# A change to a kernel

A Trainium2 kernel in Tile for eight cores. Each change is traced through the code before it is run; then its result is given, and at the end why.

## The inputs

From the reference program:

~~~python
D_MODEL = 1024
BATCH = 1
SEQ = 1024
DEPTH = 1
POOL_GROUPS = 4
POOL_WINDOWS = (2, 4, 8, 16)
POOL_GROUP_W = 128
POOL_W = POOL_GROUPS * POOL_GROUP_W
POOL_OUT_GROUP_W = D_MODEL // POOL_GROUPS
ATTN_HEADS = 16
HEAD_DIM = 64
ATTN_W = ATTN_HEADS * HEAD_DIM
Q_BLOCK = 128
N_BRANCH = 2
IN_W = POOL_W + 3 * ATTN_W + ATTN_HEADS + N_BRANCH * D_MODEL
PEER_HEADS = 8
N_KEYS = 128
N_EXPERTS = N_KEYS * N_KEYS
PEER_HALF = 128
PEER_KEY_DIM = 2 * PEER_HALF
PEER_TOPK = 16
TOK_CHUNK = 128
N_MOD = 6
EPS = 1e-6
NEG_INF = -1e30
kernel_name = "hybrid_pool_fox_peer_adaln_block"
_drawn_inputs = setup_float32
def setup_float32(seed: int = 0) -> dict:
    key = jax.random.key(0)
    ks = jax.random.split(key, 20)
    nrm = jax.random.normal
    d = D_MODEL
    x = nrm(ks[0], (BATCH, SEQ, d), jnp.float32)
    c = nrm(ks[1], (BATCH, d), jnp.float32)
    w_mod = nrm(ks[2], (DEPTH, d, N_MOD * d), jnp.float32) * (0.5 * d ** -0.5)
    b_mod = nrm(ks[3], (DEPTH, N_MOD * d), jnp.float32) * 0.02
    norm1_g = 1.0 + 0.02 * nrm(ks[4], (DEPTH, d), jnp.float32)
    w_in = nrm(ks[5], (DEPTH, d, IN_W), jnp.float32) * d ** -0.5
    b_f = jax.random.uniform(ks[6], (DEPTH, ATTN_HEADS), jnp.float32, 1.0, 4.0)
    w_pool = nrm(ks[7], (DEPTH, POOL_GROUPS, POOL_GROUP_W, POOL_OUT_GROUP_W), jnp.float32) * POOL_GROUP_W ** -0.5
    pool_scale = 1.0 + 0.02 * nrm(ks[8], (DEPTH, d), jnp.float32)
    w_out = nrm(ks[9], (DEPTH, d, d), jnp.float32) * d ** -0.5
    norm2_g = 1.0 + 0.02 * nrm(ks[10], (DEPTH, d), jnp.float32)
    peer_w_query = nrm(ks[11], (DEPTH, d, PEER_HEADS * PEER_KEY_DIM), jnp.float32) * d ** -0.5
    peer_sub_keys = nrm(ks[12], (DEPTH, PEER_HEADS, 2, N_KEYS, PEER_HALF), jnp.float32) * PEER_HALF ** -0.5
    peer_u = nrm(ks[13], (DEPTH, N_EXPERTS, d), jnp.float32) * d ** -0.5
    peer_v = nrm(ks[14], (DEPTH, N_EXPERTS, d), jnp.float32) * PEER_HEADS ** -0.5
    final_g = 1.0 + 0.02 * nrm(ks[15], (d,), jnp.float32)
    return {"x": x, "c": c, "w_mod": w_mod, "b_mod": b_mod, "norm1_g": norm1_g,
            "w_in": w_in, "b_f": b_f, "w_pool": w_pool, "pool_scale": pool_scale,
            "w_out": w_out, "norm2_g": norm2_g, "peer_w_query": peer_w_query,
            "peer_sub_keys": peer_sub_keys, "peer_u": peer_u, "peer_v": peer_v,
            "final_g": final_g}
def setup_float32(seed=0):
    import zlib
    import numpy as np
    out = dict(_drawn_inputs(seed))
    spreads = {}
    factors = {'norm1_g': 5.014, 'pool_scale': 19.243, 'norm2_g': 31.448, 'final_g': 7.76}
    for name, (base, spread) in spreads.items():
        noise = np.random.default_rng([zlib.crc32(name.encode()), seed]).standard_normal(out[name].shape)
        drawn = base * np.exp(spread * noise) if base else spread * noise
        out[name] = __import__('jax').numpy.asarray(drawn.astype(out[name].dtype))
    for name, factor in factors.items():
        out[name] = (out[name] * factor).astype(out[name].dtype)
    return out
def setup_inputs():
    return {k: jnp.asarray(v).astype(jnp.bfloat16) for k, v in setup_float32(0).items()}
~~~

## The kernel

This version passes the check below. Parts that the changes do not touch are left out, as marked.

~~~python
import numpy as np
import ml_dtypes
import concourse.bass as bass
from concourse import mybir
from concourse.kernels.custom_comms import mesh
ALL = ("core_a", "core_b", "hbm")
G = [list(range(8))]
F32 = mybir.dt.float32
BF = mybir.dt.bfloat16
U32 = mybir.dt.uint32
AF = mybir.ActivationFunctionType
OP = mybir.AluOpType
AX = mybir.AxisListType
K = 1024
def input_shard_spec():
    return {
        "w_mod": (None, ALL, None),
        "c": (None, ALL),
        "b_f": (None, ALL),
        "w_pool": (None, ("core_a", "core_b"), None, "hbm"),
        "pool_scale": (None, ALL),
        "peer_u": (None, ALL, None),
        "peer_v": (None, ALL, None),
    }
def _tables():
    bf = ml_dtypes.bfloat16
    ident = np.eye(128, dtype=np.float32).astype(bf)
    tri = np.where(np.arange(128)[None, :] <= np.arange(128)[:, None], 0.0, -1e30).astype(bf)
    iota = np.broadcast_to(np.arange(128, dtype=np.float32), (128, 128)).astype(bf)
    ones = np.ones((128, 128), dtype=bf)
    triu = (np.arange(128)[:, None] <= np.arange(128)[None, :]).astype(np.float32).astype(bf)
    cst = np.concatenate([ident, tri, iota, ones, triu], axis=1)
    fsel = np.zeros((128, 1), dtype=np.float32)
    fsel[32] = fsel[96] = -1.0
    band = np.zeros((8, 128, 4, 128), dtype=bf)
    a, b = np.arange(128)[:, None], np.arange(128)[None, :]
    for c in range(8):
        w = 2 ** (c // 2 + 1)
# ... lines 39 to 45 left out
def kernel(tc, ins, outs):
    nc = tc.nc
    V, S, P, T, SY = nc.vector, nc.scalar, nc.gpsimd, nc.tensor, nc.sync
# ... lines 49 to 52 left out
    with tc.sbuf_pool(name="arena", bufs=1) as pool, tc.psum_pool(name="ps", bufs=1) as psp:
        def at(off_k, shape, dt, name, bufs=1):
            return pool.tile(shape, dt, name=name, tag=name, offset=int(off_k * K), bufs=bufs)
        misc = [192 * K]
        def keep(shape, dt, name):
            n = int(np.prod(shape[1:])) * mybir.dt.size(dt)
            o = misc[0]
            misc[0] += (n + 31) // 32 * 32
            return pool.tile(shape, dt, name=name, tag=name, offset=o, bufs=1)
        def psa(shape, dt, name):
            return psp.tile(shape, dt, name=name, tag="a", bufs=4)
        def psb(shape, dt, name):
            return psp.tile(shape, dt, name=name, tag="b", bufs=2)
        pid = nc.partition_id()
        epsT = keep([128, 1], F32, "epsT")
        V.memset(epsT[:], 1e-6)
        cT = keep([128, 1], BF, "cT")
        cst = keep([128, 640], BF, "cst")
        ident, tri, iota = cst[:, 0:128], cst[:, 128:256], cst[:, 256:384]
        ones, triu = cst[:, 384:512], cst[:, 512:640]
        S.dma_start(out=ident, in_=cst_d[:, 0:128])
# ... lines 74 to 77 left out
        wi = ins["w_in"][0].rearrange("(k p) e -> p k e", p=128)
        wz, wn = {}, {}
        wn["v"] = at(112, [128, 8, 130], BF, "wnv")
        wz["v"] = at(104, [128, 8, 130], BF, "wzv")
        for n, nm in enumerate(("q", "k", "u", "ga", "gb")):
            wn[nm] = at(114.25 + 2 * n, [128, 8, 128], BF, "wn" + nm)
            if n < 3:
                wz[nm] = at(106.25 + 2 * n if n < 2 else 152.25, [128, 8, 128], BF, "wz" + nm)
        xa = at(0, [128, 8, 1024], BF, "xa")
        xsrc = ins["x"][0].rearrange("(i p) d -> p i d", p=128)
        def xload(*ii):
            for i in ii:
                SY.dma_start(out=xa[:, i, :], in_=xsrc[:, i, :])
# ... lines 91 to 96 left out
        def vload(t, o, nm, n):
            S.dma_start(out=t[o:o + n, :], in_=ins[nm][0].rearrange("(k p) -> k p", p=128))
# ... lines 99 to 101 left out
        E = mybir.EngineType
        ms = tc.manual_schedule(engines={E.PE, E.Activation, E.DVE, E.Pool})
        ms.__enter__()
        warm = keep([128, 1], F32, "warm")
        S.activation(out=warm[:], in_=epsT[:], func=AF.Sqrt)
        vload(vraw2, 0, "norm2_g", 8)
        vload(vraw2, 16, "pool_scale", 1)
        S.dma_start(out=vraw2[8:16, :], in_=ins["final_g"].rearrange("(k p) -> k p", p=128))
        S.dma_start(out=bfT[:], in_=ins["b_f"][0:1, :].broadcast_to([128, 2]))
# ... lines 111 to 119 left out
            T.matmul(wps[:], lhsT=wzero[:, 0:128], rhs=wzero[:], start=True, stop=True)
        P.memset(lz[:], 0.0)
        V.memset(qz[0][64:128], 0.0)
        V.memset(qz[1][0:64], 0.0)
        def modpart(w, n, nm):
            mps = psa([128, n], F32, "mps" + nm)
            for e in range(n):
                T.matmul(mps[:, e:e + 1], lhsT=w[:, e * 128:(e + 1) * 128], rhs=cT[:], start=True, stop=True)
            msend = keep([128, n], F32, "msend" + nm)
            msi = V.tensor_copy(out=msend[:], in_=mps[:])
            every = at(145 + int(nm), [128, 8, n], F32, "mev" + nm)
            mesh.tile_mesh_allgather_device(tc, every[:], msend[:], "R p f -> S p R f", replica_groups=G)
            return msi, every
        mod = keep([128, 48], F32, "mod")
        vecs = keep([128, 56], F32, "vecs")
        vecs2 = keep([128, 17], F32, "vecs2")
        def modsum(every, e0, n):
            m = mod[:, e0:e0 + n]
            V.tensor_reduce(out=m, in_=every[:].rearrange("p r f -> p f r"), axis=AX.X, op=OP.add)
            V.tensor_tensor(out=m, in0=m, in1=vecs[:, 8 + e0:8 + e0 + n], op=OP.add)
        msi, every1 = modpart(wm, 16, "1")
        P.memset(qz[0][64:65], 1.0)
        P.memset(qz[0][96:97], 1.0)
        P.memset(qz[1][0:1], 1.0)
        P.memset(qz[1][32:33], 1.0)
        sh1, sc1, gt1 = mod[:, 0:8], mod[:, 8:16], mod[:, 16:24]
        sh2, sc2, gt2 = mod[:, 24:32], mod[:, 32:40], mod[:, 40:48]
        fsel = keep([128, 1], F32, "fsel")
        band = at(145, [128, 4, 128], BF, "band")
        wpool = keep([128, 128], BF, "wpool")
        skr = at(56, [128, 16, 128], BF, "skr")
        urs = [pool.tile([128, 1024], BF, name="ur", tag="ur", offset=64 * K, bufs=8) for j in range(8)]
        usrc = ins["peer_u"][0].rearrange("(j p) d -> p j d", p=128)
        def wload(nm, base):
            SY.dma_start(out=wn[nm][:], in_=wi[:, :, bass.ds(base, 128)])
        with tc.issue_after(msi.ins):
            wload("q", pid * 128 + 512)
            wload("k", pid * 128 + 1536)
            xload(4, 5, 6, 7)
            wload("u", (pid // 2) * 128)
            SY.dma_start(out=wm2[:], in_=ins["w_mod"][0, :, 2048:6144])
            SY.dma_start(out=fsel[:], in_=fsel_d[:, :])
            SY.dma_start(out=band[:], in_=band_d[bass.ds(pid, 1), :, :, :].rearrange("o p n f -> (o p) n f"))
            wload("ga", pid * 128 + 3600)
            wload("gb", pid * 128 + 4624)
            SY.dma_start(out=wpool[:], in_=ins["w_pool"][0, 0])
            SY.dma_start(out=cst[:, 128:640], in_=cst_d[:, 128:640])
        def late_loads():
            for t in [skr] + urs:
                V.memset((t[0:1, 0, 0:1] if len(t.shape) == 3 else t[0:1, 0:1]), 0.0)
            SY.dma_start(out=skr[:], in_=ins["peer_sub_keys"][0].rearrange("h s n c -> n (h s) c"))
            for j in range(8):
                SY.dma_start(out=urs[j][:], in_=ins["peer_u"][0, j * 128:(j + 1) * 128, :])
        ss = keep([128, 8], F32, "ss")
        rs_ = keep([128, 8], F32, "rs_")
        rsb = keep([128, 2, 8], BF, "rsb")
        rB = at(28, [128, 1024], F32, "rB")
        hA = at(32, [128, 8, 1024], BF, "hA")
        def xtr(i, e):
            t = (psb if i in (4, 5) else psa)([128, 8, 128], BF, "xps")
            for k in range(8):
                T.transpose(t[:, k, :], xa[:, i, k * 128:(k + 1) * 128], ident)
            (S.copy if e == "S" else V.tensor_copy)(out=hA[:, :, i * 128:(i + 1) * 128], in_=t[:])
        def tr2(t, q, k, src):
            for g in range(2):
                hs = slice(64 * g, 64 * g + 64)
                T.transpose(t[:, g, q, k, :], src[hs, :], ident[hs, hs])
        def xtr2(i0, e0, e1):
            t = psb([128, 2, 2, 8, 64], BF, "xps2")
            for q in range(2):
                for k in range(8):
                    tr2(t, q, k, xa[:, i0 + q, k * 128:(k + 1) * 128])
            for q, e in enumerate((e0, e1)):
                o = hA[:, :, (i0 + q) * 128:(i0 + q + 1) * 128].rearrange("p k (g e) -> p g k e", g=2)
                (S.copy if e == "S" else V.tensor_copy)(out=o, in_=t[:, :, q])
        def jkt():
            return at(184, [128, 1024], BF, "jk", bufs=2)
        def gram(i):
            t = psb([128, 128], F32, "gram")
            for k in range(8):
                h = hA[:, k, i * 128:(i + 1) * 128]
                T.matmul(t[:], lhsT=h, rhs=h, start=(k == 0), stop=(k == 7))
            V.scalar_tensor_tensor(out=jkt()[:, 0:128], in0=t[:], scalar=1.0, in1=ident, op0=OP.mult, op1=OP.mult,
                                   accum_out=ss[:, i:i + 1])
        def square(i, e):
            if e == "S":
                S.activation(out=jkt()[:], in_=xa[:, i, :], func=AF.Square, accum_out=ss[:, i:i + 1])
            else:
                V.scalar_tensor_tensor(out=jkt()[:], in0=xa[:, i, :], scalar=1.0, in1=xa[:, i, :], op0=OP.mult,
                                       op1=OP.mult, accum_out=ss[:, i:i + 1])
        def rstd(hf):
            hs = slice(4 * hf, 4 * hf + 4)
            S.activation(out=rs_[:, hs], in_=ss[:, hs], func=AF.Sqrt, bias=epsT[:], scale=1.0 / 1024)
            V.reciprocal(out=rs_[:, hs], in_=rs_[:, hs])
            V.tensor_copy(out=rsb[:, 0, hs], in_=rs_[:, hs])
            V.tensor_tensor(out=rsb[:, 1, hs], in0=rs_[:, hs], in1=rsb[:, 0, hs], op=OP.subtract)
        def rbc(hf):
            t = psa([128, 512], F32, "rbp")
            for i in range(4):
                for s_ in range(2):
                    T.matmul(t[:, i * 128:(i + 1) * 128],
                             lhsT=rsb[:, s_, 4 * hf + i:4 * hf + i + 1].broadcast_to([128, 128]), rhs=ident,
                             start=(s_ == 0), stop=(s_ == 1))
            S.copy(out=rB[:, hf * 512:(hf + 1) * 512], in_=t[:])
        xtr(0, "V")
        xtr(1, "S")
        vps = psb([128, 74], BF, "vps")
        T.transpose(vps[:, 0:56], vraw[:], ident[0:56, 0:56])
        V.tensor_copy(out=vecs[:], in_=vps[:, 0:56])
        xtr(2, "S")
        gram(0)
        gram(1)
        modsum(every1, 0, 16)
        g1s = keep([128, 8], F32, "g1s")
        V.scalar_tensor_tensor(out=g1s[:], in0=sc1, scalar=1.0, in1=vecs[:, 0:8], op0=OP.add, op1=OP.mult)
        sh1b = keep([128, 2, 8], BF, "sh1b")
        V.tensor_copy(out=sh1b[:, 0], in_=sh1)
        V.tensor_tensor(out=sh1b[:, 1], in0=sh1, in1=sh1b[:, 0], op=OP.subtract)
        def wscale(nm, eng, k0=0, k1=8):
            n = wn[nm].shape[2]
            eng.tensor_tensor(out=wz[nm][:, k0:k1], in0=wn[nm][:, k0:k1],
                              in1=g1s[:, k0:k1].unsqueeze(2).broadcast_to([128, k1 - k0, n]), op=OP.mult)
        def wscale3(nm):
            for k in range(8):
                o, i_, g = wz[nm][:, k], wn[nm][:, k], g1s[:, k:k + 1]
                if k < 4:
                    V.tensor_scalar(out=o, in0=i_, scalar1=g, scalar2=None, op0=OP.mult)
                elif k < 6:
                    S.activation(out=o, in_=i_, func=AF.Copy, scale=g)
            wscale(nm, P, 6, 8)
        wscale3("v")
        vB = keep([128, 130], F32, "vB")
        bqp = keep([128, 3], F32, "bqp")
        def vbias():
            t = psa([128, 130], F32, "vbp")
            for k in range(8):
                for s_ in range(2):
                    T.matmul(t[:], lhsT=sh1b[:, s_, k:k + 1].broadcast_to([128, 128]), rhs=wn["v"][:, k, :],
                             start=(k == 0 and s_ == 0), stop=(k == 7 and s_ == 1))
            V.tensor_copy(out=vB[:], in_=t[:])
            V.tensor_tensor(out=vB[:, 128:130], in0=vB[:, 128:130], in1=bfT[:], op=OP.add)
        def cbias(n, nm, c):
            t = psa([128, 1], F32, "cbp")
            for k in range(8):
                for s_ in range(2):
                    T.matmul(t[:], lhsT=wn[nm][:, k, :], rhs=sh1b[:, s_, k:k + 1],
                             start=(k == 0 and s_ == 0), stop=(k == 7 and s_ == 1))
            V.tensor_scalar(out=bqp[:, n:n + 1], in0=t[:], scalar1=c, scalar2=None, op0=OP.mult)
        ps05 = keep([128, 1], F32, "ps05")
        def zmm(w, hf, name):
            t = psa([128, 512], F32, name)
            for k in range(8):
                T.matmul(t[:], lhsT=w[:, k, 0:128], rhs=hA[:, k, hf * 512:(hf + 1) * 512],
                         start=(k == 0), stop=(k == 7))
            return t
        def tk(ap, hf):
            return ap[:, hf * 512:(hf + 1) * 512]
        pl = at(48, [128, 1024], BF, "pl")
        yaG = at(52, [128, 1024], F32, "yaG")
        tgb = at(149.25, [128, 1024], BF, "tgb")
        zvt = at(176, [128, 8, 130], F32, "zvt")
        zvp = {}
        def zv_mm(i0, n):
            t = psa([128, 3, 130], F32, "zv")
            for i in range(n):
                for k in range(8):
                    T.matmul(t[:, i, :], lhsT=hA[:, k, (i0 + i) * 128:(i0 + i + 1) * 128], rhs=wz["v"][:, k, :],
                             start=(k == 0), stop=(k == 7))
                zvp[i0 + i] = t[:, i, :]
        def zv_out(i0, n):
            for i in range(i0, i0 + n):
                V.scalar_tensor_tensor(out=zvt[:, i, :], in0=zvp[i], scalar=rs_[:, i:i + 1], in1=vB[:],
                                       op0=OP.mult, op1=OP.add)
        def vcopy(hf):
            hs = slice(4 * hf, 4 * hf + 4)
            P.tensor_copy(out=vz[:, hs, :], in_=zvt[:, hs, 0:128])
        def zu_mm(t, tiles):
            for i in tiles:
                for k in range(8):
                    T.matmul(t[:, i % 4, :], lhsT=hA[:, k, i * 128:(i + 1) * 128], rhs=wz["u"][:, k, :],
                             start=(k == 0), stop=(k == 7))
        def zu_hi(hf, t):
            for i in range(4):
                j = 4 * hf + i
                S.activation(out=ut[:, 0, j, :], in_=t[:, i, :], func=AF.Copy, scale=rs_[:, j:j + 1])
        def zu_lo(hf, t):
            for i in range(4):
                j = 4 * hf + i
                V.scalar_tensor_tensor(out=ut[:, 1, j, :], in0=t[:, i, :], scalar=rs_[:, j:j + 1], in1=ut[:, 0, j, :],
                                       op0=OP.mult, op1=OP.subtract)
        zqp = {}
        def zq_mm(hf):
            zqp[hf] = zmm(wz["q"], hf, "zq")
        def zq_out(hf):
            t = zqp[hf]
            z = at(16, [128, 512], F32, "zt", bufs=2)
            V.scalar_tensor_tensor(out=z[:], in0=t[:], scalar=0.125, in1=tk(rB, hf), op0=OP.mult, op1=OP.mult)
            for a in range(2):
                hs = slice(64 * a, 64 * a + 64)
                S.activation(out=tk(qz[a][hs], hf), in_=z[hs], func=AF.Identity, bias=bqp[hs, 0:1])
        def zk(hf):
            t = zmm(wz["k"], hf, "zk")
            V.tensor_tensor(out=tk(kz[0][0:64], hf), in0=t[0:64], in1=tk(rB[0:64], hf), op=OP.mult)
            V.tensor_tensor(out=tk(kz[1][64:128], hf), in0=t[64:128], in1=tk(rB[64:128], hf), op=OP.mult)
        def zqk(hf):
            zq_mm(hf)
            zq_out(hf)
            zk(hf)
        def pooling(hf):
            t = psa([128, 4, 128], F32, "pool")
            for i in range(4 * hf, 4 * hf + 4):
                if i:
                    terms = [(0, i, 0, 128), (1, i, 0, 128), (0, i - 1, 1, 16), (1, i - 1, 1, 16)]
                else:
                    terms = [(0, 0, 2, 128), (0, 0, 3, 128), (1, 0, 2, 128)]
                for n, (s_, ti, b, w) in enumerate(terms):
                    T.matmul(t[:, i % 4, 0:w], lhsT=ut[:, s_, ti, :], rhs=band[:, b, 0:w], start=(n == 0),
                             stop=(n == len(terms) - 1))
            (S.copy if hf else V.tensor_copy)(out=tk(pl, hf), in_=t[:].rearrange("p i t -> p (i t)"))
        fx = keep([128, 2, 8, 2], F32, "fx")
        fe = keep([128, 8, 2], F32, "fe")
        zm = keep([128, 8, 2], F32, "zm")
        fb = keep([128, 2, 2, 8, 2], BF, "fb")
        def forget0():
            zf = zvt[:, :, 128:130]
            V.tensor_scalar(out=zm[:], in0=zf, scalar1=0.0, scalar2=None, op0=OP.min)
            V.scalar_tensor_tensor(out=fe[:], in0=zm[:], scalar=2.0, in1=zf, op0=OP.mult, op1=OP.subtract)
            S.activation(out=fe[:], in_=fe[:], func=AF.Exp)
            S.activation(out=fe[:], in_=fe[:], func=AF.Ln, bias=1.0)
        def forget1():
            V.tensor_tensor(out=fx[:, 0], in0=fe[:], in1=zm[:], op=OP.subtract)
            for a in range(2):
                V.tensor_tensor_scan(out=fx[:, 1, :, a], data0=ones[:, 0:8], data1=fx[:, 0, :, a], initial=0.0,
                                     op0=OP.mult, op1=OP.add)
            V.tensor_tensor(out=fx[:, 1], in0=fx[:, 1], in1=fx[:, 0], op=OP.subtract)
            V.tensor_copy(out=fb[:, 0], in_=fx[:])
            V.tensor_tensor(out=fb[:, 1], in0=fx[:], in1=fb[:, 0], op=OP.subtract)
            for s_ in range(2):
                for a in range(2):
                    c0 = 64 * (1 - a)
                    for c1 in (c0, c0 + 32):
                        V.tensor_copy(out=lz[:, s_, :, :, c1], in_=fb[:, s_, :, :, a])
        fps, fhi = [], at(172, [128, 1024], BF, "fhi")
        def frows_mm():
            fps.append(psb([128, 1024], F32, "fps"))
            for i in range(8):
                for n, (s_, kd) in enumerate(((0, 0), (0, 1), (1, 0), (1, 1))):
                    T.matmul(fps[0][:, i * 128:(i + 1) * 128], lhsT=lz[:, s_, kd, i, :], rhs=(ones if kd else triu),
                             start=(n == 0), stop=(n == 3))
        def frows_hi():
            for hf in range(2):
                S.copy(out=tk(fhi, hf), in_=tk(fps[0], hf))
        def frows_kz():
            for hf in range(2):
                for a in range(2):
                    hs = slice(64 - 64 * a, 128 - 64 * a)
                    V.scalar_tensor_tensor(out=tk(kz[a][hs], hf), in0=tk(fhi[hs], hf), scalar=fsel[hs, 0:1],
                                           in1=tk(fps[0][hs], hf), op0=OP.mult, op1=OP.add)
        def gate_out(n, hf, t):
            z = at(16, [128, 512], F32, "zt", bufs=2)
            V.tensor_tensor(out=z[:], in0=t[:], in1=tk(rB, hf), op=OP.mult)
            c = 1 if n == "ga" else 2
            S.activation(out=tk((yaG if n == "ga" else tgb)[:], hf), in_=z[:], func=AF.Tanh, scale=0.5,
                         bias=bqp[:, c:c + 1])
        def gate(n, hf):
            gate_out(n, hf, zmm(wz[n], hf, "z" + n))
        def yap(hf):
            cs = slice(hf * 512, (hf + 1) * 512)
            t2 = psa([128, 512], F32, "yap")
            T.matmul(t2[:], lhsT=wpool[:], rhs=pl[:, cs], start=True, stop=True)
            t2s = at(141 + 2 * hf, [128, 512], F32, "t2s%d" % hf)
            S.activation(out=t2s[:], in_=t2[:], func=AF.Copy, scale=ps05[:])
            V.scalar_tensor_tensor(out=yaG[:, cs], in0=yaG[:, cs], scalar=1.0, in1=t2s[:], op0=OP.add, op1=OP.mult)
        square(2, "S")
        square(3, "S")
        rstd(0)
        vbias()
        xtr(3, "V")
        zv_mm(0, 3)
        zv_mm(3, 1)
        cbias(0, "q", 0.125)
        wscale3("q")
        zv_out(0, 4)
        vcopy(0)
        zq_mm(0)
        rbc(0)
        wscale3("k")
        square(4, "S")
        zq_out(0)
        square(5, "S")
        square(6, "V")
        zk(0)
        square(7, "S")
        xtr2(4, "V", "V")
        xtr2(6, "S", "S")
        rstd(1)
        wscale("u", P)
        vps2 = psa([128, 18], BF, "vps2")
        T.transpose(vps2[:, 0:17], vraw2[:], ident[0:17, 0:17])
        V.tensor_copy(out=vecs2[:], in_=vps2[:, 0:17])
        V.tensor_scalar(out=ps05[:], in0=vecs2[:, 16:17], scalar1=0.5, scalar2=None, op0=OP.mult)
        zv_mm(4, 3)
        zv_out(4, 3)
        zv_mm(7, 1)
        zv_out(7, 1)
        S.activation(out=warm[:], in_=hA[:, 7, 1023:1024], func=AF.Exp, scale=0.0)
        rbc(1)
        forget0()
        msi2, every2 = modpart(wm2, 32, "2")
        late_loads()
        vcopy(1)
        for n, nm in enumerate(("ga", "gb")):
            wz[nm] = at(2 * n, [128, 8, 128], BF, "wz" + nm)
            wscale(nm, P)
        xT = keep([128, 8, 128], BF, "xT")
        P.tensor_copy(out=xT[:], in_=hA[:, :, bass.ds(pid * 128, 128)])
        forget1()
        zqk(1)
        frows_mm()
        frows_hi()
        S.activation(out=warm[:], in_=warm[:], func=AF.Exp, scale=0.0)
        cbias(1, "ga", 0.5)
        cbias(2, "gb", 0.5)
        frows_kz()
        zu0 = psa([128, 4, 128], F32, "zu")
        zu_mm(zu0, range(4))
        zu_hi(0, zu0)
        wout = at(176, [128, 8, 1024], BF, "wout")
        SY.dma_start(out=wout[:], in_=ins["w_out"][0].rearrange("(k p) e -> p k e", p=128))
        wqs = []
        for c4 in range(4):
            wqs.append(at(80 + 8 * c4, [128, 2, 2048], BF, "wq%d" % c4))
            SY.dma_start(out=wqs[c4][:],
                         in_=ins["peer_w_query"][0, c4 * 256:(c4 + 1) * 256, :].rearrange("(k p) e -> p k e", p=128))
        urs += [at(112 + 2 * j if j < 6 else 48 + 2 * j, [128, 1024], BF, "ur%d" % (j + 8)) for j in range(8)]
        for j in range(8, 16):
            SY.dma_start(out=urs[j][:], in_=usrc[:, j, :])
        ysend = at(50, [128, 8, 128], BF, "ysend")
        units = [(i, a) for i in range(7, -1, -1) for a in range(2)]
        pend, ybs = [], {}
        sps_, st_, p_, ptp_, pt_ = {}, {}, {}, {}, {}
        def s_mm(n):
            i, a = units[n]
            L = (i + 1) * 128
            D = L - 128
            sps = sps_[n] = psb([128, 1024], F32, "sps")
            for o in range(0, D, 512):
                w = min(512, D - o)
                T.matmul(sps[:, o:o + w], lhsT=qz[a][:, D:L], rhs=kz[a][:, o:o + w], start=True, stop=True)
            T.matmul(sps[:, D:L], lhsT=qz[a][:, D:L], rhs=kz[a][:, D:L], start=True, stop=False)
            T.matmul(sps[:, D:L], lhsT=ident, rhs=tri, start=False, stop=True)
        def s_max(n):
            L = (units[n][0] + 1) * 128
            st = st_[n] = pool.tile([128, 4], F32, name="st", tag="st", offset=(174 * K), bufs=6)
            V.tensor_reduce(out=st[:, 0:1], in_=sps_[n][:, 0:L], axis=AX.X, op=OP.max, negate=True)
        def s_exp(n):
            L = (units[n][0] + 1) * 128
            p = p_[n] = at(162.25, [128, 1024], BF, "p", bufs=4)
            S.activation(out=p[:, 0:L], in_=sps_[n][:, 0:L], func=AF.Exp, bias=st_[n][:, 0:1],
                         accum_out=st_[n][:, 1:2])
        def s_norm(n):
            L = (units[n][0] + 1) * 128
            st, p = st_[n], p_[n]
            V.reciprocal(out=st[:, 2:3], in_=st[:, 1:2])
            P.tensor_scalar(out=p[:, 0:L], in0=p[:, 0:L], scalar1=st[:, 2:3], scalar2=0.5, op0=OP.mult, op1=OP.mult)
        def p_tr(n):
            i, a = units[n]
            ptp = psa([128, 8, 128], BF, "ptp")
            for j in range(i + 1):
                T.transpose(ptp[:, j, :], p_[n][:, j * 128:(j + 1) * 128], ident)
            pt = pt_[n] = at(154.25, [128, 8, 128], BF, "pt", bufs=4)
            (V.tensor_copy if a else S.copy)(out=pt[:, 0:i + 1, :], in_=ptp[:, 0:i + 1, :])
        def p_v(n):
            i = units[n][0]
            ybs[i] = psa([128, 128], F32, "ybp")
            for j in range(i + 1):
                for a in range(2):
                    hs = slice(64 * a, 64 * a + 64)
                    T.matmul(ybs[i][hs, :], lhsT=vz[:, j, hs], rhs=pt_[n - 1 + a][:, j, :], start=(j == 0), stop=(j == i))
        def y_out(i):
            cs = slice(i * 128, i * 128 + 128)
            yt = at(151.25, [128, 128], F32, "yt", bufs=2)
            V.scalar_tensor_tensor(out=yt[:], in0=tgb[:, cs], scalar=1.0, in1=ybs[i][:], op0=OP.add, op1=OP.mult)
            P.tensor_tensor(out=ysend[:, i, :], in0=yaG[:, cs], in1=yt[:], op=OP.add)
        gz = {}
        def gate_mm(nm, hf, k0):
            if k0 == 0:
                gz[nm] = psa([128, 512], F32, "z" + nm)
            for k in range(k0, k0 + 2):
                T.matmul(gz[nm][:], lhsT=wz[nm][:, k, 0:128], rhs=hA[:, k, hf * 512:(hf + 1) * 512], start=(k == 0),
                         stop=(k == 7))
            if k0 == 6:
                gate_out(nm, hf, gz[nm])
        zu1 = []
        def zu1_mm(i0):
            if i0 == 0:
                zu1.append(psa([128, 4, 128], F32, "zu"))
            zu_mm(zu1[0], range(4 + i0, 6 + i0))
            if i0 == 2:
                zu_hi(1, zu1[0])
        work = [lambda: zu_lo(0, zu0)] + [lambda i0=i0: zu1_mm(i0) for i0 in (0, 2)]
        work += [lambda: gate_mm("ga", 1, 0), lambda: zu_lo(1, zu1[0])]
        work += [lambda k0=k0: gate_mm("ga", 1, k0) for k0 in range(2, 8, 2)] + [lambda: pooling(1)]
        work += [lambda k0=k0: gate_mm("gb", 1, k0) for k0 in range(0, 8, 2)] + [lambda: yap(1), lambda: pooling(0)]
        work += [lambda nm=nm, k0=k0: gate_mm(nm, 0, k0) for nm in ("ga", "gb") for k0 in range(0, 8, 2)]
        work.append(lambda: yap(0))
        tps = {}
        g2s = keep([128, 8], F32, "g2s")
        def sk_mm():
            tps["sk"] = psb([128, 2, 2, 8, 64], BF, "tps")
            for b in range(16):
                tr2(tps["sk"], b // 8, b % 8, skr[:, b, :])
        def sk_out():
            skT = tps["skT"] = at(128.5, [128, 16, 128], BF, "skT")
            for q in range(2):
                V.tensor_copy(out=skT[:, 8 * q:8 * q + 8, :].rearrange("p b (g e) -> p g b e", g=2), in_=tps["sk"][:, :, q])
        def u_mm(j0, pair=False):
            if pair:
                t = [psa([128, 2, 8, 64], BF, "tpg") for g in range(2)]
            else:
                tb = psb([128, 2, 2, 8, 64], BF, "tpu")
                t = [tb[:, g] for g in range(2)]
            tps[j0] = t
            for q in range(2):
                for k in range(8):
                    for g in range(2):
                        hs = slice(64 * g, 64 * g + 64)
                        T.transpose(t[g][:, q, k, :], urs[j0 + q][hs, k * 128:(k + 1) * 128], ident[hs, hs])
        def u_out(j0, engs, gs=(0, 1)):
            o = UT[:, j0:j0 + 2].rearrange("p q k (g e) -> p g q k e", g=2)
            for g in gs:
                {"S": S.copy, "V": V.tensor_copy}[engs[g]](out=o[:, g], in_=tps[j0][g][:, :])
        def utrans(j0, engs):
            u_mm(j0)
            u_out(j0, engs)
        N = len(units)
        for n in range(N + 6):
# ... lines 557 to 571 left out
            if n == 13:
                modsum(every2, 16, 32)
                V.scalar_tensor_tensor(out=g2s[:], in0=sc2, scalar=1.0, in1=vecs2[:, 0:8], op0=OP.add, op1=OP.mult)
            if n == 16:
                sk_mm()
                S.activation(out=warm[:], in_=p_[N - 1][:, 0:1], func=AF.Sqrt, scale=0.0, bias=epsT[:])
        yrecv = keep([128, 8, 128], BF, "yrecv")
        mesh.tile_mesh_alltoall_device(tc, yrecv[:], ysend[:], replica_groups=G)
        UT = at(0, [128, 16, 8, 128], BF, "UT")
# ... lines 581 to 583 left out
        u_mm(4, True)
        wps = psa([128, 512], F32, "wps2")
        for _ in range(4):
            T.matmul(wps[:], lhsT=ident, rhs=wout[:, 7, 0:512], start=True, stop=True)
# ... lines 588 to 591 left out
        for m in range(8):
            t = psa([128, 128], F32, "prj")
            for r in range(8):
                T.matmul(t[:], lhsT=wout[:, r, m * 128:(m + 1) * 128],
                         rhs=yrecv[:, r, :], start=(r == 0), stop=(r == 7))
            V.scalar_tensor_tensor(out=x1[:, m, :], in0=t[:], scalar=gt1[:, m:m + 1], in1=xT[:, m, :],
                                   op0=OP.mult, op1=OP.add)
            S.activation(out=sq2[:, m, :], in_=x1[:, m, :], func=AF.Square)
            S.activation(out=xg[:, m, :], in_=x1[:, m, :], func=AF.Copy, scale=g2s[:, m:m + 1])
        ssp = psa([128, 128], F32, "n2ss")
        for k in range(8):
            T.matmul(ssp[:], lhsT=ones, rhs=sq2[:, k, :], start=(k == 0), stop=(k == 7))
# ... lines 604 to 607 left out
        rr2 = keep([128, 128], F32, "rr2")
        S.activation(out=rr2[:], in_=ssp[:], func=AF.Sqrt, bias=epsT[:], scale=1.0 / 1024)
        V.reciprocal(out=rr2[:], in_=rr2[:])
        h2T = keep([128, 2, 8, 64], BF, "h2T")
        for kh in range(4):
# ... lines 613 to 615 left out
        for k in range(8):
            o, i_ = h2T[:, :, k, :], xg[:, k, :].rearrange("p (h t) -> p h t", h=2)
            if k < 5:
                S.activation(out=o, in_=i_, func=AF.Identity, bias=sh2[:, k:k + 1])
            else:
                V.tensor_scalar(out=o, in0=i_, scalar1=sh2[:, k:k + 1], scalar2=None, op0=OP.add)
        u_out(8, "VV")
        u_out(6, "SS")
# ... lines 624 to 629 left out
        def qmm(b):
            t = psa([128, 4, 128], F32, "qp")
            for m in range(4):
                hp = b * 4 + m
                for k in range(8):
                    T.matmul(t[:, m, :], lhsT=wqs[k // 2][:, k % 2, hp * 128:(hp + 1) * 128], rhs=h2T[:, :, k, :],
                             start=(k == 0), stop=(k == 7))
            S.copy(out=qpT[:, b * 4:b * 4 + 4, :], in_=t[:])
        def smm(b):
            t = psa([128, 4, 128], F32, "scp")
            for m in range(4):
                hp = b * 4 + m
                T.matmul(t[:, m, :], lhsT=qpT[:, hp, :], rhs=skT[:, hp, :], start=True, stop=True)
            S.copy(out=sc[:, b * 4:b * 4 + 4, :], in_=t[:])
        for b in range(4):
# ... lines 645 to 651 left out
            if b in (1, 2):
                u_out(10 + 2 * b, "VV")
        S.activation(out=warm[:], in_=qpT[:, 15, 0:1], func=AF.Gelu, scale=0.0)
        smm(3)
        ic16 = keep([128, 16, 16], BF, "ic16")
        P.tensor_copy(out=ic16[:], in_=iota[:, 0:16].unsqueeze(2).broadcast_to([128, 16, 16]))
        io8 = at(176, [128, 128, 8], BF, "io8")
        P.tensor_copy(out=io8[:], in_=iota.unsqueeze(2).broadcast_to([128, 128, 8]))
        ms.__exit__(None, None, None)
        Vt = at(32, [128, 16, 1024], BF, "Vt")
        for q in range(4):
# ... lines 663 to 666 left out
        NEG = -3.0e38
# ... lines 668 to 675 left out
        V.tensor_copy(out=ib[:], in_=i16[:])
# ... lines 677 to 685 left out
        V.tensor_tensor(out=cd[:, :, 0:64].rearrange("p h (a b) -> p h a b", a=8),
                        in0=s1[:, :, 0:8].unsqueeze(3).broadcast_to([128, 8, 8, 8]),
                        in1=s2[:, :, 0:8].unsqueeze(2).broadcast_to([128, 8, 8, 8]), op=OP.add)
        V.tensor_tensor(out=cd[:, :, 64:72], in0=s1[:, :, 0:1].broadcast_to([128, 8, 8]), in1=s2[:, :, 8:16], op=OP.add)
        V.tensor_tensor(out=cd[:, :, 72:80], in0=s2[:, :, 0:1].broadcast_to([128, 8, 8]), in1=s1[:, :, 8:16], op=OP.add)
# ... lines 691 to 699 left out
        gm = at(160, [128, 8, 16], F32, "gm")
        V.tensor_tensor(out=gm[:], in0=gv[:], in1=gv[:, :, 0:1].broadcast_to([128, 8, 16]), op=OP.subtract)
        S.activation(out=gm[:], in_=gm[:], func=AF.Exp)
        gs = keep([128, 8], F32, "gs")
        V.tensor_reduce(out=gs[:], in_=gm[:], axis=AX.X, op=OP.add)
        V.reciprocal(out=gs[:], in_=gs[:])
        gb16 = at(166.5, [128, 128], BF, "gb16")
        V.tensor_tensor(out=gb16[:].rearrange("p (h k) -> p h k", h=8), in0=gm[:],
# ... lines 708 to 710 left out
        V.tensor_single_scalar(out=aI[:], in_=gif, scalar=3, op=OP.logical_shift_right)
        bI = at(161, [128, 128], U32, "bI")
        V.tensor_single_scalar(out=bI[:], in_=gif, scalar=7, op=OP.bitwise_and)
        pos = at(161.5, [128, 128], F32, "pos")
        V.tensor_copy(out=pos[:], in_=gif)
        m0 = at(162, [128, 128], F32, "m0")
        V.tensor_scalar(out=m0[:], in0=pos[:], scalar1=64.0, scalar2=None, op0=OP.is_lt)
        m2 = at(162.5, [128, 128], F32, "m2")
        V.tensor_scalar(out=m2[:], in0=pos[:], scalar1=72.0, scalar2=None, op0=OP.is_ge)
        af = at(163, [128, 128], F32, "af")
        V.tensor_tensor(out=af[:], in0=aI[:], in1=m0[:], op=OP.mult)
        t1 = at(163.5, [128, 128], F32, "t1")
        V.scalar_tensor_tensor(out=t1[:], in0=pos[:], scalar=-64.0, in1=m2[:], op0=OP.add, op1=OP.mult)
        ab = at(164, [128, 128], BF, "ab")
        V.tensor_tensor(out=ab[:], in0=af[:], in1=t1[:], op=OP.add)
        bf_ = at(164.25, [128, 128], F32, "bf_")
        V.tensor_tensor(out=bf_[:], in0=bI[:], in1=m0[:], op=OP.mult)
        V.tensor_tensor(out=m0[:], in0=m0[:], in1=m2[:], op=OP.add)
        V.tensor_scalar(out=m0[:], in0=m0[:], scalar1=-1.0, scalar2=1.0, op0=OP.mult, op1=OP.add)
        V.scalar_tensor_tensor(out=t1[:], in0=pos[:], scalar=-56.0, in1=m0[:], op0=OP.add, op1=OP.mult)
        bb = at(164.75, [128, 128], BF, "bb")
        V.tensor_tensor(out=bb[:], in0=bf_[:], in1=t1[:], op=OP.add)
        rank = []
        for s_, rk in ((0, ab), (1, bb)):
# ... lines 735 to 743 left out
            rank.append(iib)
        trp = psa([128, 3, 128], BF, "trp")
        T.transpose(trp[:, 0, :], rank[0][:].rearrange("p h k -> p (h k)"), ident)
        T.transpose(trp[:, 1, :], rank[1][:].rearrange("p h k -> p (h k)"), ident)
        T.transpose(trp[:, 2, :], gb16[:], ident)
        prT = keep([128, 3, 128], BF, "prT")
        V.tensor_copy(out=prT[:], in_=trp[:])
        wrecv = []
        for hf in range(2):
            ws = at(144 + 16 * hf, [128, 128, 64], BF, "ws%d" % hf)
            for t8 in range(8):
                tk0 = hf * 64 + t8 * 8
                def bc(n):
                    return prT[:, n, tk0:tk0 + 8].unsqueeze(1).broadcast_to([128, 128, 8])
# ... lines 758 to 762 left out
                for q2 in range(2):
                    wp = psa([128, 4, 128], F32, "wp")
                    for q in range(4):
                        T.matmul(wp[:, q, :], lhsT=o2[:, :, q2 * 4 + q], rhs=o1[:, :, q2 * 4 + q], start=True, stop=True)
# ... lines 767 to 773 left out
        for hf in range(2):
            for j in range(16):
                t = psb([128, 8, 64], F32, "g1")
                for k in range(8):
                    T.matmul(t[:], lhsT=UT[:, j, k, :], rhs=hall[:, :, hf, k, :],
                             start=(k == 0), stop=(k == 7))
                S.activation(out=act[:, j, hf], in_=t[:], func=AF.Gelu)
        fg = vecs2[:, 8:16]
        def bk(ap, n):
            return ap.unsqueeze(2).broadcast_to([128, 8, n])
        for hf in range(2):
# ... lines 785 to 787 left out
        def gemm2(pi, hooks={}):
            hf, o, n = pieces[pi]
            rs = at((176, 184, 188, 190)[pi], [128, 8, 8, n], BF, "rs%d" % pi)
            for m in range(8):
                if m in hooks:
                    hooks[m]()
                t = psa([128, 8, n], F32, "g2")
                for j in range(16):
                    T.matmul(t[:], lhsT=Vt[:, j, m * 128:(m + 1) * 128], rhs=act[:, j, hf, :, o:o + n],
# ... lines 797 to 802 left out
        def final(pi, ro):
# ... lines 804 to 812 left out
            def f0():
                if pi < len(pieces) - 1:
                    V.tensor_reduce(out=x2[:], in_=ro[:].rearrange("p r m t -> p m t r"), axis=AX.X, op=OP.add)
                    acc = x2
                else:
                    acc = psa([128, 8, n], F32, "rsum")
                    for r in range(8):
                        T.matmul(acc[:], lhsT=ident, rhs=ro[:, r], start=(r == 0), stop=(r == 7))
                V.tensor_tensor(out=x2[:], in0=acc[:], in1=bk(gt2, n), op=OP.mult)
                V.tensor_tensor(out=x2[:], in0=x2[:], in1=x1[:, :, t0:t0 + n], op=OP.add)
                S.activation(out=sq[:], in_=x2[:], func=AF.Square)
                V.tensor_tensor(out=xf[:], in0=x2[:], in1=bk(fg, n), op=OP.mult)
            def f1():
# ... lines 826 to 829 left out
                for m in range(8):
                    T.transpose(ops_[0:n, m, :], xf[:, m, :], ident)
                S.activation(out=rr[0:n], in_=ssp[0:n], func=AF.Sqrt, bias=epsT[0:n], scale=1.0 / 1024)
                V.reciprocal(out=rr[0:n], in_=rr[0:n])
                V.tensor_scalar(out=fo[0:n, 0:512], in0=ops_[0:n, 0:4].rearrange("p m d -> p (m d)"),
                                scalar1=rr[0:n], scalar2=None, op0=OP.mult)
                S.activation(out=fo[0:n, 512:1024], in_=ops_[0:n, 4:8].rearrange("p m d -> p (m d)"),
                             func=AF.Copy, scale=rr[0:n])
            def f2():
                mesh.tile_mesh_allgather_device(tc, fa_[0:n], fo[0:n], "R p f -> S p R f", replica_groups=G)
                SY.dma_start(out=outs[0][0].rearrange("(r p) d -> p r d", p=128)[t0:t0 + n], in_=fa_[0:n])
            return f0, f1, f2
        S.activation(out=warm[:], in_=act[:, 15, 1, 7, 63:64], func=AF.Sqrt, scale=0.0, bias=epsT[:])
        with tc.manual_schedule():
            fin = final(0, gemm2(0))
# ... lines 845 to 852 left out
~~~

## The check

Each version is built for the chip and then run in the instruction-level simulator with its race detector on. The run must end, and the outputs must be finite and agree with the reference within bounds. A version can fail by a data race, a semaphore race, a deadlock, NaN or inf, wrong values, a read of memory that it has not written, or a refusal by the build. The simulator fills memory that was never written with NaN and refuses most reads of bytes that still belong to an earlier tile. Tile gives a tile its slot at its first write; tiles of one tag take their slots in the order in which the code first writes them, while other ready work may be reordered; a deadlock over slots is found when the kernel is built.

## Change 1, to the kernel above

~~~diff
--- before.py
+++ after.py
@@ -207,10 +207,12 @@
             else:
                 V.scalar_tensor_tensor(out=jkt()[:], in0=xa[:, i, :], scalar=1.0, in1=xa[:, i, :], op0=OP.mult,
                                        op1=OP.mult, accum_out=ss[:, i:i + 1])
+        def rsq(out, in_):
+            S.activation(out=out, in_=in_, func=AF.Sqrt, bias=epsT[0:out.shape[0]], scale=1.0 / 1024)
+            V.reciprocal(out=out, in_=out)
         def rstd(hf):
             hs = slice(4 * hf, 4 * hf + 4)
-            S.activation(out=rs_[:, hs], in_=ss[:, hs], func=AF.Sqrt, bias=epsT[:], scale=1.0 / 1024)
-            V.reciprocal(out=rs_[:, hs], in_=rs_[:, hs])
+            rsq(rs_[:, hs], ss[:, hs])
             V.tensor_copy(out=rsb[:, 0, hs], in_=rs_[:, hs])
             V.tensor_tensor(out=rsb[:, 1, hs], in0=rs_[:, hs], in1=rsb[:, 0, hs], op=OP.subtract)
         def rbc(hf):
@@ -317,14 +319,12 @@
             for a in range(2):
                 hs = slice(64 * a, 64 * a + 64)
                 S.activation(out=tk(qz[a][hs], hf), in_=z[hs], func=AF.Identity, bias=bqp[hs, 0:1])
-        def zk(hf):
-            t = zmm(wz["k"], hf, "zk")
+        def zk_mm(hf):
+            zqp[2 + hf] = zmm(wz["k"], hf, "zk")
+        def zk_out(hf):
+            t = zqp[2 + hf]
             V.tensor_tensor(out=tk(kz[0][0:64], hf), in0=t[0:64], in1=tk(rB[0:64], hf), op=OP.mult)
             V.tensor_tensor(out=tk(kz[1][64:128], hf), in0=t[64:128], in1=tk(rB[64:128], hf), op=OP.mult)
-        def zqk(hf):
-            zq_mm(hf)
-            zq_out(hf)
-            zk(hf)
         def pooling(hf):
             t = psa([128, 4, 128], F32, "pool")
             for i in range(4 * hf, 4 * hf + 4):
@@ -337,17 +337,11 @@
                              stop=(n == len(terms) - 1))
             (S.copy if hf else V.tensor_copy)(out=tk(pl, hf), in_=t[:].rearrange("p i t -> p (i t)"))
         fx = keep([128, 2, 8, 2], F32, "fx")
-        fe = keep([128, 8, 2], F32, "fe")
-        zm = keep([128, 8, 2], F32, "zm")
         fb = keep([128, 2, 2, 8, 2], BF, "fb")
         def forget0():
             zf = zvt[:, :, 128:130]
-            V.tensor_scalar(out=zm[:], in0=zf, scalar1=0.0, scalar2=None, op0=OP.min)
-            V.scalar_tensor_tensor(out=fe[:], in0=zm[:], scalar=2.0, in1=zf, op0=OP.mult, op1=OP.subtract)
-            S.activation(out=fe[:], in_=fe[:], func=AF.Exp)
-            S.activation(out=fe[:], in_=fe[:], func=AF.Ln, bias=1.0)
+            S.activation(out=fx[:, 0], in_=zf, func=AF.Softplus, scale=-1.0)
         def forget1():
-            V.tensor_tensor(out=fx[:, 0], in0=fe[:], in1=zm[:], op=OP.subtract)
             for a in range(2):
                 V.tensor_tensor_scan(out=fx[:, 1, :, a], data0=ones[:, 0:8], data1=fx[:, 0, :, a], initial=0.0,
                                      op0=OP.mult, op1=OP.add)
@@ -390,59 +384,63 @@
             t2s = at(141 + 2 * hf, [128, 512], F32, "t2s%d" % hf)
             S.activation(out=t2s[:], in_=t2[:], func=AF.Copy, scale=ps05[:])
             V.scalar_tensor_tensor(out=yaG[:, cs], in0=yaG[:, cs], scalar=1.0, in1=t2s[:], op0=OP.add, op1=OP.mult)
-        square(2, "S")
-        square(3, "S")
-        rstd(0)
+        gram(2)
         vbias()
         xtr(3, "V")
         zv_mm(0, 3)
+        wscale3("q")
+        gram(3)
         zv_mm(3, 1)
-        cbias(0, "q", 0.125)
-        wscale3("q")
+        rstd(0)
         zv_out(0, 4)
         vcopy(0)
         zq_mm(0)
         rbc(0)
         wscale3("k")
         square(4, "S")
+        cbias(0, "q", 0.125)
         zq_out(0)
-        square(5, "S")
-        square(6, "V")
-        zk(0)
-        square(7, "S")
         xtr2(4, "V", "V")
+        square(5, "V")
+        zk_mm(0)
+        zk_out(0)
+        square(6, "S")
+        square(7, "V")
         xtr2(6, "S", "S")
+        wscale("u", P)
         rstd(1)
-        wscale("u", P)
+        S.activation(out=warm[:], in_=rs_[:, 7:8], func=AF.Softplus, scale=0.0)
+        zv_mm(4, 2)
+        zv_out(4, 2)
+        zv_mm(6, 2)
+        zv_out(6, 2)
+        forget0()
+        zq_mm(1)
+        rbc(1)
+        zq_out(1)
+        vcopy(1)
         vps2 = psa([128, 18], BF, "vps2")
         T.transpose(vps2[:, 0:17], vraw2[:], ident[0:17, 0:17])
-        V.tensor_copy(out=vecs2[:], in_=vps2[:, 0:17])
-        V.tensor_scalar(out=ps05[:], in0=vecs2[:, 16:17], scalar1=0.5, scalar2=None, op0=OP.mult)
-        zv_mm(4, 3)
-        zv_out(4, 3)
-        zv_mm(7, 1)
-        zv_out(7, 1)
-        S.activation(out=warm[:], in_=hA[:, 7, 1023:1024], func=AF.Exp, scale=0.0)
-        rbc(1)
-        forget0()
+        V.tensor_copy(out=vecs2[:, 0:16], in_=vps2[:, 0:16])
+        V.tensor_scalar(out=ps05[:], in0=vps2[:, 16:17], scalar1=0.5, scalar2=None, op0=OP.mult)
+        zk_mm(1)
         msi2, every2 = modpart(wm2, 32, "2")
         late_loads()
-        vcopy(1)
+        forget1()
+        zk_out(1)
         for n, nm in enumerate(("ga", "gb")):
             wz[nm] = at(2 * n, [128, 8, 128], BF, "wz" + nm)
             wscale(nm, P)
         xT = keep([128, 8, 128], BF, "xT")
         P.tensor_copy(out=xT[:], in_=hA[:, :, bass.ds(pid * 128, 128)])
-        forget1()
-        zqk(1)
+        zu0 = psa([128, 4, 128], F32, "zu")
+        zu_mm(zu0, range(4))
         frows_mm()
         frows_hi()
         S.activation(out=warm[:], in_=warm[:], func=AF.Exp, scale=0.0)
         cbias(1, "ga", 0.5)
         cbias(2, "gb", 0.5)
         frows_kz()
-        zu0 = psa([128, 4, 128], F32, "zu")
-        zu_mm(zu0, range(4))
         zu_hi(0, zu0)
         wout = at(176, [128, 8, 1024], BF, "wout")
         SY.dma_start(out=wout[:], in_=ins["w_out"][0].rearrange("(k p) e -> p k e", p=128))
~~~

### Trace

1. Diff by hunk.
 - `rsq` is added; `rstd` calls it on `rs_[:, hs]`, `ss[:, hs]`.
 - `zk` splits into `zk_mm` (key `2 + hf` of `zqp`, a tag "a" tile) and `zk_out`; `zqk` goes.
 - `fe` and `zm` go; `forget0` becomes one `AF.Softplus` into `fx[:, 0]`, and `forget1` loses its subtract.
 - `square(2)`, `square(3)` become `gram(2)`, `gram(3)` (tag "b", tag "jk"); the engines of squares 5 to 7 change.
 - `rstd(0)`, `cbias(0)`, `wscale("u")`, `rbc(1)`, `zq_mm(1)`, `vcopy(1)`, `forget0`, `forget1`, `zu_mm` move; `zv_mm(4,3)`/`(7,1)` become `(4,2)`/`(6,2)`.
 - The Exp warm-up becomes a Softplus one reading `rs_[:, 7:8]`.
 - `vecs2` is written only in columns 0:16; `ps05` comes straight from `vps2`.

2. `rsq`: `out=rs_[:, hs]` has shape [128, 4], so `epsT[0:128]` is the former bias. ScalarE writes, VectorE inverts in place. For hf=1 the columns are 4:8. The same two instructions result.

3. Softplus arithmetic. Formerly `zm = min(z,0)`, `fe = 2*zm - z = -|z|`, then ln(1+exp(-|z|)) minus `zm`. For z=3: ln(1+e^-3) - 0 = 0.0486. For z=-2: ln(1+e^-2)+2 = 2.127. The new line gives softplus(-z) from `scale=-1.0`: 0.0486 and 2.127. The input `zvt[:, :, 128:130]` and output `fx[:, 0]` are both [128, 8, 2], F32 in SBUF. With `b_f` in 1 to 4 plus a unit-scale projection, the argument is moderate and nothing overflows. The values agree.

4. Is Softplus an available function? The Trainium skill's ScalarE page lists members of `ActivationFunctionType` ending in an ellipsis; Softplus is not named there. It also says that a load is placed before each activation needing one. Visible anchors are Sqrt, Softplus, Exp with Tanh, and Gelu, under the eight-set limit. Nothing printed closes whether the function can be built and simulated; it stays an open risk and no fault is established.

5. Who writes `fx[:, 0]` before `forget1`? `forget0` on ScalarE, placed after `zv_out(6, 2)`; all eight rows of `zvt` come from `zv_out(0,4)`, `(4,2)`, `(6,2)`. The scan reads `fx[:, 0, :, a]`, then `fx[:, 1]` is subtracted, then `fb` takes both halves. No remaining printed line names `fe` or `zm`. Their 64 bytes each leave `keep` smaller, so space improves.

6. `gram(2)` and `gram(3)`. `gram(2)` reads `hA[:, k, 256:384]`, written by `xtr(2, "S")` before it; `gram(3)` reads columns 384:512 after `xtr(3, "V")`. Each takes the diagonal of h^T h against `ident`, hence the sum of squares over 1024 features: columns 2 and 3 of `ss`. Columns 4 to 7 come from squares 4 (S), 5 (V), 6 (S), 7 (V). Thus `rstd(0)` and `rstd(1)` find all columns written.

7. Tag "b", two slots: wps(0), vps(1), gram0(0), gram1(1), gram2(0), gram3(1), xps2 for 4 (0), xps2 for 6 (1), fps(0), sps0(1). gram2 needs gram0's VectorE reader, already queued before `modsum`. gram3 needs gram1's reader, likewise. xps2(4) needs gram2's reader, which VectorE issues before `vB`; xps2(6) needs gram3's reader, before `rstd(0)`. fps needs the two VectorE copies of `xtr2(4, "V", "V")`. No reader sits behind a later PE product.

8. Tag "jk", two slots: gram2, gram3, sq4, sq5, sq6, sq7. sq4 (S) waits for gram2 (V); sq5 (V) for gram3 (V); sq6 (S) for sq4 (S); sq7 (V) for sq5. All predecessors are earlier in their queues.

9. Tag "a", four slots, traced here as if they were taken in rotation: xps2nd, vbp, xps3, zvA(0-2), zvB(3), zq0, rbp0, cbp, zk0, zvC(4,5), zvD(6,7), zq1, rbp1, vps2, zk1, mps2, zu0, cbp-ga, cbp-gb.
 - zvB waits for the ScalarE copy of `xtr(2)`; zq0 for the vbp copy; rbp0 for the xps3 copy.
 - cbp waits for zvA, read by `zv_out`, which needs `rs_` from `rstd(0)`. That needs gram3, before zvB on PE. No cycle.
 - In rotation zk0 waits for zvB, and zvC at worst for zq0: its reader in `zq_out(0)` needs `rB` from `rbc(0)`, earlier on PE.
 - In rotation zvD waits for rbp0's ScalarE copy, zq1 for cbp, rbp1 for zk0 (`zk_out(0)`), vps2 for zvC, zk1 for zvD.
 - mps2 waits for zq1: `zq_out(1)` needs `rbc(1)`, on PE two products before. zu0 waits for rbp1's copy.
 - cbp-ga waits for vps2 (two VectorE reads, before the `msend` copy). cbp-gb waits for zk1, read by `zk_out(1)` after `late_loads` and `forget1`.

10. Can VectorE stall before `zk_out(1)`? The queue is: `zq_out(1)`, `vecs2`, `ps05`, the `msend2` copy (PE mps2), `late_loads` memsets, `forget1`, `zk_out(1)`. The memsets wait for no prior user of 56K or of 64K to 80K, as no earlier tile lies there; `modpart(wm2...)` and `zk_mm(1)` precede them on PE. `frows_mm` then waits on `lz` from `forget1`, ahead of it. No loop closes.

11. zu0 is held to `zu_lo(0, zu0)`, now with two cbp tiles after it rather than none. In rotation the first ptp takes the mps2 slot if it is the loop's first tag "a" tile, and the second tag "a" tile of the loop takes the zu0 slot. Could that tile come before `zu_lo` on VectorE with a VectorE reader queued ahead? `zu_lo` is `work[0]`, ahead of every `zu1_mm`; `ptp(1)` would need an Exp and a normalisation first. The loop's dispatch lines are left out, so the exact position is not shown; `work[0]` being first makes a cycle unlikely.

12. `cbias(0)` moved: it writes `bqp[:, 0:1]`, read by `zq_out(0)` on ScalarE. The order is `wscale3("k")`, `square(4)`, `cbias`, `zq_out(0)`. The bias is written first.

13. `zq_out(1)` reads `rB` 512:1024, written by `rbc(1)` from `rsb` of `rstd(1)`, before it. `zk_out(1)` reads the same. The two `zt` slots hold z0 and z1. `zqp` keys are 0, 1, 2, 3, so `zk_mm` does not replace a zq tile.

14. `vps2`: bf16 [128, 18], column 16 at byte 32, element aligned; the PSUM page permits VectorE to read any dtype so. One PSUM input, immediate 0.5, SBUF output. The bf16 value widens equally. `vecs2` readers printed are 0:8 and 8:16, both written; column 16 has no printed reader.

15. `wscale("u", P)` writes `wz["u"]` before `zu_mm`; `wn["u"]` is DMA-loaded. `vcopy(1)` reads `zvt` rows 4 to 7 after both `zv_out` calls and before `wout` takes 176K, whose write waits for the earlier tile's readers, ScalarE's `forget0` included. Likewise `wz["ga"]` at 0 waits for `xa` readers, all queued earlier. `zv_mm` with two tiles uses 1040 bytes of one bank, its groups run one after the other.

16. The warm-up reads `rs_[:, 7:8]`, written by `rstd(1)`; it is finite, and `scale=0.0` gives ln 2. The Exp warm-up later reads that finite value.

17. Weighing: no fault is established. The riskiest new access is ScalarE's Softplus into `fx[:, 0]`: its data is closed by `zv_out(6, 2)` before `forget0()`, while its availability is not closed. Second is zu0's longer hold, eased by `work[0]`. The forecast is a pass, with a build refusal over Softplus as the chief alternative.

Verdict before the run: it passes the check (chance of passing: 70 in 100).

### Result

The version passed the check.

## Why change 1 passed

A near version read memory that it had not written, or went out of bounds:

~~~text
concourse.bass_interp.WorkerFailure: Worker process crashed during simulation: 1 (exit code 1), 2 (exit code 1), 3 (exit code 1), 4 (exit code 1), 5 (exit code 1), 6 (exit code 1), 7 (exit code 1), 8 (exit code 1)
Worker 1 raised RuntimeError: Attempt to read data for sbuf tensor bqp_302 (id: 61) accessed memory that's uninitialized
(The other workers' errors are in this exception's `raised`, and on stderr.)
~~~

From that version to this one:

~~~diff
--- before.py
+++ after.py
@@ -338,15 +338,9 @@
             (S.copy if hf else V.tensor_copy)(out=tk(pl, hf), in_=t[:].rearrange("p i t -> p (i t)"))
         fx = keep([128, 2, 8, 2], F32, "fx")
-        fe = keep([128, 8, 2], F32, "fe")
-        zm = keep([128, 8, 2], F32, "zm")
         fb = keep([128, 2, 2, 8, 2], BF, "fb")
         def forget0():
             zf = zvt[:, :, 128:130]
-            V.tensor_scalar(out=zm[:], in0=zf, scalar1=0.0, scalar2=None, op0=OP.min)
-            V.scalar_tensor_tensor(out=fe[:], in0=zm[:], scalar=2.0, in1=zf, op0=OP.mult, op1=OP.subtract)
-            S.activation(out=fe[:], in_=fe[:], func=AF.Exp)
-            S.activation(out=fe[:], in_=fe[:], func=AF.Ln, bias=1.0)
+            S.activation(out=fx[:, 0], in_=zf, func=AF.Softplus, scale=-1.0)
         def forget1():
-            V.tensor_tensor(out=fx[:, 0], in0=fe[:], in1=zm[:], op=OP.subtract)
             for a in range(2):
                 V.tensor_tensor_scan(out=fx[:, 1, :, a], data0=ones[:, 0:8], data1=fx[:, 0, :, a], initial=0.0,
@@ -405,4 +399,5 @@
         wscale3("k")
         square(4, "S")
+        cbias(0, "q", 0.125)
         zq_out(0)
         xtr2(4, "V", "V")
@@ -414,7 +409,6 @@
         xtr2(6, "S", "S")
         wscale("u", P)
-        cbias(0, "q", 0.125)
         rstd(1)
-        S.activation(out=warm[:], in_=rs_[:, 7:8], func=AF.Exp, scale=0.0)
+        S.activation(out=warm[:], in_=rs_[:, 7:8], func=AF.Softplus, scale=0.0)
         zv_mm(4, 2)
         zv_out(4, 2)
~~~

The place that could most easily have broken is the moved `cbias(0, "q", 0.125)`. It is the only writer of `bqp[:, 0:1]`, through `out=bqp[:, n:n + 1]` with n = 0. `zq_out(0)` reads that column twice, as `bias=bqp[hs, 0:1]` for both halves of the partitions.

Tile orders a read after writes that the code has already issued. A read placed ahead of the only write has no producer to wait for. This follows from the code and the message together.

The near version shows it. There `zq_out(0)` followed `square(4, "S")` directly, and `cbias(0, "q", 0.125)` came only after `wscale("u", P)`. Its run stopped with `sbuf tensor bqp_302` and "accessed memory that's uninitialized". The message does not name the reader, but the activations in `zq_out(0)` are the only printed readers of `bqp` issued ahead of their writer: `gate_out` reads columns 1 and 2, after `cbias(1, "ga", 0.5)` and `cbias(2, "gb", 0.5)`.

In this version `cbias(0, "q", 0.125)` stands between `square(4, "S")` and `zq_out(0)`, so VectorE's write precedes ScalarE's read as a tracked dependency. In the kernel before the change the call stood earlier still, before `wscale3("q")`.

The Softplus rewrite is sound too: -min(z, 0) + ln(1 + exp(-|z|)) equals softplus(-z). `forget0()` follows `zv_out(6, 2)`, so all eight rows of `zvt` are written.

The trace in hindsight. The forecast was right. Step 12 decided it: "The bias is written first." Step 17 instead ranked Softplus as the riskiest access.

Step 9 is false in one count: "on PE two products before". By its own list rbp1, vps2, zk1, mps2, the `rbc(1)` tile is three before; the conclusion stands, since it is still earlier on PE. Step 3 is false in "a unit-scale projection": the inputs multiply `norm1_g` by 5.014, so the projection is several times wider. Its conclusion stands, as the run's outputs were finite and agreed with the reference.

The result settles step 4's doubt, as the build and simulator accept `AF.Softplus`; no run on a chip is shown. It also settles step 11: no slot deadlock arises from zu0's longer hold. Step 11 rested on the left-out loop dispatch, and its "first ptp takes the mps2 slot" is a guess.

To carry over. When a change reorders helper calls that share a small buffer, check for each moved call that the only writer of a column, here `cbias` for `bqp[:, 0:1]`, is still issued before its first reader.
